# Stick-breaking attention: high and low value parts stacked in one stationary operand, output halves added afterwards, suffix triangle matmuls issued per bank

A Trainium2 kernel in raw Bass, reviewed for correctness before it was run.

## The reference

~~~python
import math
import jax, jax.numpy as jnp
from jax import lax
import numpy as np
D_MODEL = 1024
BATCH = 1
SEQ = 512
DEPTH = 1
CHUNK = 64
N_META = 16
SB_HEADS = 4
SB_HEAD_DIM = 64
SB_WIDTH = SB_HEADS * SB_HEAD_DIM
SSM_WIDTH = D_MODEL // 2
SSM_GROUP = 16
SSM_GROUPS = SSM_WIDTH // SSM_GROUP
SSM_STATE = 64
FFN_DIM = ((8 * D_MODEL // 3 + 127) // 128) * 128
CONV_WIDTH = 3
Q_BLOCK = 128
N_BRANCH = 2
IN_WIDTH = 3 * SB_WIDTH + SSM_WIDTH + N_BRANCH * D_MODEL
RMS_EPS = 1e-6
DT_MIN = 1e-3
DT_MAX = 1e-1
A_RE_MAX = -1e-4
kernel_name = "hybrid_stickbreak_s5_convffn"
def rmsnorm(x, g):
    xf = x.astype(jnp.float32)
    y = xf * lax.rsqrt(jnp.mean(xf * xf, axis=-1, keepdims=True) + RMS_EPS)
    return (y * g.astype(jnp.float32)).astype(x.dtype)
def stick_breaking_attention(q, k, v):
    b, l, h, dh = q.shape
    nb = l // Q_BLOCK
    q = q.transpose(0, 2, 1, 3)
    k = k.transpose(0, 2, 1, 3)
    v = v.transpose(0, 2, 1, 3)
    scale = dh ** -0.5
    ar = jnp.arange(Q_BLOCK)
    tri = (ar[:, None] >= ar[None, :]).astype(jnp.float32)
    def pair(p):
        def step(carry, s):
            acc, out, out_lo = carry
            second = s > p
            i = jnp.where(second, nb - 1 - p, p)
            j = jnp.where(second, nb - 1 - p - (s - p - 1), p - s)
            fresh = (s == 0) | (s == p + 1)
            acc = jnp.where(fresh, 0.0, acc)
            out = jnp.where(fresh, 0.0, out)
            qb = lax.dynamic_slice_in_dim(q, i * Q_BLOCK, Q_BLOCK, axis=2)
            kb = lax.dynamic_slice_in_dim(k, j * Q_BLOCK, Q_BLOCK, axis=2)
            vb = lax.dynamic_slice_in_dim(v, j * Q_BLOCK, Q_BLOCK, axis=2)
            z = jnp.einsum('bhqd,bhkd->bhqk', qb, kb) * scale
            mask = (j * Q_BLOCK + ar)[None, :] < (i * Q_BLOCK + ar)[:, None]
            log_keep = jnp.where(mask, jax.nn.log_sigmoid(-z), 0.0)
            rev = jnp.einsum('bhqk,kj->bhqj', log_keep, tri)
            attn = jnp.exp(jnp.where(mask, z + rev + acc[..., None], -jnp.inf))
            out = out + jnp.einsum('bhqk,bhkd->bhqd', attn, vb)
            acc = acc + jnp.sum(log_keep, axis=-1)
            out_lo = jnp.where(s == p, out, out_lo)
            return (acc, out, out_lo), None
        init = (jnp.zeros((b, h, Q_BLOCK), jnp.float32),
                jnp.zeros((b, h, Q_BLOCK, dh), jnp.float32),
                jnp.zeros((b, h, Q_BLOCK, dh), jnp.float32))
        (_, out_hi, out_lo), _ = lax.scan(step, init, jnp.arange(nb + 1))
        return out_lo, out_hi
    lo, hi = lax.map(pair, jnp.arange(nb // 2))
    blocks = jnp.concatenate([lo, hi[::-1]], axis=0)
    return blocks.transpose(1, 0, 3, 2, 4).reshape(b, l, h * dh)
def s5_ssm(u, a_re, a_im, log_step, b_re, b_im, c_re, c_im, d_skip):
    lam_re = jnp.minimum(a_re, A_RE_MAX)
    lam_im = a_im
    step = jnp.exp(log_step)[:, None]
    mag = jnp.exp(lam_re * step)
    abar_re = mag * jnp.cos(lam_im * step)
    abar_im = mag * jnp.sin(lam_im * step)
    den = lam_re * lam_re + lam_im * lam_im
    nr = abar_re - 1.0
    f_re = (nr * lam_re + abar_im * lam_im) / den
    f_im = (abar_im * lam_re - nr * lam_im) / den
    bbar_re = f_re[:, :, None] * b_re - f_im[:, :, None] * b_im
    bbar_im = f_re[:, :, None] * b_im + f_im[:, :, None] * b_re
    bu_re = jnp.einsum('blgh,gph->blgp', u, bbar_re)
    bu_im = jnp.einsum('blgh,gph->blgp', u, bbar_im)
    def combine(e1, e2):
        a1r, a1i, x1r, x1i = e1
        a2r, a2i, x2r, x2i = e2
        return (a2r * a1r - a2i * a1i,
                a2r * a1i + a2i * a1r,
                a2r * x1r - a2i * x1i + x2r,
                a2r * x1i + a2i * x1r + x2i)
    ar = jnp.broadcast_to(abar_re, bu_re.shape)
    ai = jnp.broadcast_to(abar_im, bu_re.shape)
    _, _, xr, xi = lax.associative_scan(combine, (ar, ai, bu_re, bu_im), axis=1)
    y = (jnp.einsum('blgp,ghp->blgh', xr, c_re)
         - jnp.einsum('blgp,ghp->blgh', xi, c_im)
         + d_skip * u)
    return y
def causal_dwconv(x, w, bias):
    l = x.shape[1]
    xp = jnp.pad(x, ((0, 0), (CONV_WIDTH - 1, 0), (0, 0)))
    return sum(xp[:, j:j + l] * w[j] for j in range(CONV_WIDTH)) + bias
def hybrid_layer(h, norm1_g, w_in, q_norm_g, k_norm_g, ssm_a_re, ssm_a_im, ssm_log_step,
                 ssm_b_re, ssm_b_im, ssm_c_re, ssm_c_im, ssm_d, w_glu, b_glu,
                 w_attn_proj, w_ssm_proj, w_o, norm2_g, w_up, conv_w, conv_b, w_down):
    b, l, _ = h.shape
    f32 = jnp.float32
    xn = rmsnorm(h, norm1_g)
    proj = xn @ w_in
    q, k, v, u, gates = jnp.split(
        proj, [SB_WIDTH, 2 * SB_WIDTH, 3 * SB_WIDTH, 3 * SB_WIDTH + SSM_WIDTH], axis=-1)
    q = rmsnorm(q.reshape(b, l, SB_HEADS, SB_HEAD_DIM), q_norm_g).astype(f32)
    k = rmsnorm(k.reshape(b, l, SB_HEADS, SB_HEAD_DIM), k_norm_g).astype(f32)
    v = v.reshape(b, l, SB_HEADS, SB_HEAD_DIM).astype(f32)
    attn = stick_breaking_attention(q, k, v).astype(h.dtype)
    uf = u.astype(f32).reshape(b, l, SSM_GROUPS, SSM_GROUP)
    y = s5_ssm(uf, ssm_a_re.astype(f32), ssm_a_im.astype(f32), ssm_log_step.astype(f32),
               ssm_b_re.astype(f32), ssm_b_im.astype(f32), ssm_c_re.astype(f32),
               ssm_c_im.astype(f32), ssm_d.astype(f32)).reshape(b, l, SSM_WIDTH)
    g = jax.nn.gelu(y)
    ssm = (g * jax.nn.sigmoid(g @ w_glu.astype(f32) + b_glu.astype(f32))).astype(h.dtype)
    gate_a, gate_s = jnp.split(gates, N_BRANCH, axis=-1)
    mixed = (jax.nn.sigmoid(gate_a) * (attn @ w_attn_proj)
             + jax.nn.sigmoid(gate_s) * (ssm @ w_ssm_proj))
    h = h + mixed @ w_o
    xn = rmsnorm(h, norm2_g)
    up = causal_dwconv(xn @ w_up, conv_w, conv_b)
    gate_f, val_f = jnp.split(up, 2, axis=-1)
    h = h + (jax.nn.silu(gate_f) * val_f) @ w_down
    return h
def setup_inputs(seed: int = 0) -> dict:
    key = jax.random.key(seed)
    ks = jax.random.split(key, 24)
    f32 = jnp.float32
    nrm = lambda k, shape, s: (jax.random.normal(k, shape, f32) * s).astype(f32)
    n_idx = jnp.arange(SSM_STATE, dtype=f32)
    log_step = jax.random.uniform(ks[8], (DEPTH, SSM_GROUPS), f32,
                                  math.log(DT_MIN), math.log(DT_MAX))
    return {
        "x": nrm(ks[0], (BATCH, SEQ, D_MODEL), 1.0),
        "meta_tokens": nrm(ks[1], (N_META, D_MODEL), 1.0),
        "norm1_g": 1.0 + nrm(ks[2], (DEPTH, D_MODEL), 0.01),
        "w_in": nrm(ks[3], (DEPTH, D_MODEL, IN_WIDTH), D_MODEL ** -0.5),
        "q_norm_g": 1.0 + nrm(ks[4], (DEPTH, SB_HEAD_DIM), 0.01),
        "k_norm_g": 1.0 + nrm(ks[5], (DEPTH, SB_HEAD_DIM), 0.01),
        "ssm_a_re": -0.5 * (1.0 + nrm(ks[6], (DEPTH, SSM_GROUPS, SSM_STATE), 0.01)),
        "ssm_a_im": math.pi * n_idx + nrm(ks[7], (DEPTH, SSM_GROUPS, SSM_STATE), 0.01),
        "ssm_log_step": log_step,
        "ssm_b_re": nrm(ks[9], (DEPTH, SSM_GROUPS, SSM_STATE, SSM_GROUP), (2 * SSM_GROUP) ** -0.5),
        "ssm_b_im": nrm(ks[10], (DEPTH, SSM_GROUPS, SSM_STATE, SSM_GROUP), (2 * SSM_GROUP) ** -0.5),
        "ssm_c_re": nrm(ks[11], (DEPTH, SSM_GROUPS, SSM_GROUP, SSM_STATE), (2 * SSM_STATE) ** -0.5),
        "ssm_c_im": nrm(ks[12], (DEPTH, SSM_GROUPS, SSM_GROUP, SSM_STATE), (2 * SSM_STATE) ** -0.5),
        "ssm_d": nrm(ks[13], (DEPTH, SSM_GROUPS, SSM_GROUP), 1.0),
        "w_glu": nrm(ks[14], (DEPTH, SSM_WIDTH, SSM_WIDTH), SSM_WIDTH ** -0.5),
        "b_glu": nrm(ks[15], (DEPTH, SSM_WIDTH), 0.01),
        "w_attn_proj": nrm(ks[16], (DEPTH, SB_WIDTH, D_MODEL), SB_WIDTH ** -0.5),
        "w_ssm_proj": nrm(ks[17], (DEPTH, SSM_WIDTH, D_MODEL), SSM_WIDTH ** -0.5),
        "w_o": nrm(ks[18], (DEPTH, D_MODEL, D_MODEL), D_MODEL ** -0.5),
        "norm2_g": 1.0 + nrm(ks[19], (DEPTH, D_MODEL), 0.01),
        "w_up": nrm(ks[20], (DEPTH, D_MODEL, 2 * FFN_DIM), D_MODEL ** -0.5),
        "conv_w": nrm(ks[21], (DEPTH, CONV_WIDTH, 2 * FFN_DIM), CONV_WIDTH ** -0.5),
        "conv_b": nrm(ks[22], (DEPTH, 2 * FFN_DIM), 0.01),
        "w_down": nrm(ks[23], (DEPTH, FFN_DIM, D_MODEL), FFN_DIM ** -0.5),
    }
def reference(x, meta_tokens, norm1_g, w_in, q_norm_g, k_norm_g, ssm_a_re, ssm_a_im, ssm_log_step,
              ssm_b_re, ssm_b_im, ssm_c_re, ssm_c_im, ssm_d, w_glu, b_glu,
              w_attn_proj, w_ssm_proj, w_o, norm2_g, w_up, conv_w, conv_b, w_down):
    b = x.shape[0]
    l_real = N_META + x.shape[1]
    l_pad = -(-l_real // (2 * Q_BLOCK)) * (2 * Q_BLOCK)
    meta = jnp.broadcast_to(meta_tokens[None].astype(x.dtype), (b, N_META, D_MODEL))
    h = jnp.concatenate([meta, x], axis=1)
    h = jnp.pad(h, ((0, 0), (0, l_pad - l_real), (0, 0)))
    for i in range(DEPTH):
        h = hybrid_layer(h, norm1_g[i], w_in[i], q_norm_g[i], k_norm_g[i],
                         ssm_a_re[i], ssm_a_im[i], ssm_log_step[i],
                         ssm_b_re[i], ssm_b_im[i], ssm_c_re[i], ssm_c_im[i], ssm_d[i],
                         w_glu[i], b_glu[i], w_attn_proj[i], w_ssm_proj[i], w_o[i],
                         norm2_g[i], w_up[i], conv_w[i], conv_b[i], w_down[i])
    return h[:, N_META:l_real]
_drawn_inputs = setup_inputs
def setup_inputs(seed=0):
    import zlib
    import numpy as np
    out = dict(_drawn_inputs(seed))
    spreads = {}
    factors = {'norm1_g': 8.0,
     'q_norm_g': 8.0,
     'k_norm_g': 8.0,
     'ssm_a_re': 64.0,
     'ssm_a_im': 40.408,
     'ssm_log_step': 40.328,
     'ssm_b_re': 57.776,
     'ssm_b_im': 57.92,
     'ssm_c_re': 57.32,
     'ssm_c_im': 57.576,
     'b_glu': 58.151,
     'norm2_g': 31.598,
     'conv_b': 32.596}
    for name, (base, spread) in spreads.items():
        noise = np.random.default_rng([zlib.crc32(name.encode()), seed]).standard_normal(out[name].shape)
        drawn = base * np.exp(spread * noise) if base else spread * noise
        out[name] = __import__('jax').numpy.asarray(drawn.astype(out[name].dtype))
    for name, factor in factors.items():
        out[name] = (out[name] * factor).astype(out[name].dtype)
    return out
~~~

## The kernel before

This version passed the check below.

Parts that the change does not touch are left out, as marked.

~~~python
from contextlib import ExitStack
import concourse.bass as bass
from concourse import mybir
F32 = mybir.dt.float32
F32R = mybir.dt.float32r
BF16 = mybir.dt.bfloat16
ALU = mybir.AluOpType
ACT = mybir.ActivationFunctionType
P = 128
D = 1024
SEQ = 512
META = 16
L = META + SEQ
LATE0 = 12
LL = L - LATE0
HL, HLL = L // 2, LL // 2
KD = D // P
HEADS, DH = 4, 64
SBW = HEADS * DH
SW = 512
GROUPS, GH, ST = 32, 16, 64
KS = SW // P
PAIRS = GROUPS // 2
FFN = 2816
KF = FFN // P
EPS = 1e-6
TT_ROWS = 88
NTT = L // TT_ROWS
T8 = 8
NC = L // T8
RP = PAIRS // 4
ROUNDS = 4
UT = 11
NEG = -1e30
TWO_PI = 6.283185307179586
# ... lines 36 to 38 left out
ROUND_MAGIC = 12582912.0
PI_BELOW = 3.1415925
A_RE_MAX = -1e-4
BC_DMAS = 6
PAR_DMAS = 9
STK_DMAS = 4
Q_LAST = 512
(S_STEP, S_MAG, S_SIN, S_SINH, S_COS, S_TH, S_LST, S_LRE, S_N, S_FR, S_FI, S_D2, S_D4, S_DEN, S_NR,
 S_T1, S_T2) = range(17)
U_SSM, U_K, U_V, U_Q, U_GATE, U_GLU, U_PROJ, U_WO, U_UP, U_DOWN, U_END = \
    0, 4, 6, 8, 10, 26, 28, 36, 44, 88, 104
KEY0 = (0, 128, 256, 384, 400)
REGIONS = ((0, 0, 0, 12, 256), (0, 244, 1, 128, 256),
           (1, 0, 0, 256, 528), (2, 0, 1, 256, 528),
           (3, 0, 2, 256, 528), (3, 272, 3, 384, 528), (3, 416, 4, 512, 528))
BANK_COLS = (372, 272, 272, 432)
BANK_OFF = (0, 372, 644, 916)
ATT_COLS = 1348
AB = 4
BANKS = (2, 3, 0, 1)
Q_SPLIT = 256
STEPS = {0: [("spread", 0), ("columns", 0), ("small", 0)],
         1: [("columns", 1), ("powers", 0)], 2: [("b_factor", 0)], 5: [("norm", 0), ("prep", 0)],
         6: [("norm", 1), ("turn_v", 0)], 7: [("turn_v", 1), ("turns", 0), ("state", 0)],
         8: [("prep", 1)], 9: [("norm", 2), ("readout", 0)],
         10: [("norm", 3), ("state", 1)], 11: [("prep", 2)], 12: [("readout", 1)],
         13: [("state", 2)], 14: [("prep", 3)], 15: [("readout", 2)],
         16: [("state", 3)], 17: [("readout", 3)],
         18: [("scores", 0)], 19: [("suffix", 0)], 20: [("values", 0), ("scores", 1)],
         21: [("suffix", 1)], 22: [("values", 1), ("scores", 2), ("gelu", 0)],
         23: [("suffix", 2), ("gelu", 1)], 24: [("values", 2), ("scores", 3)],
         25: [("suffix", 3)], 26: [("values", 3)]}
MOVES = {2: [("u_write", 0)], 3: [("u_write", 1)], 4: [("u_write", 2), ("u_read", 0)],
         5: [("u_write", 3), ("u_read", 1)], 6: [("toep", 0)], 10: [("y_write", 0), ("toep", 1)],
         11: [("u_read", 2)], 13: [("y_write", 1), ("toep", 2)], 14: [("u_read", 3)],
         16: [("y_write", 2), ("toep", 3)], 19: [("y_write", 3)], 20: [("y_read", 0)]}
ROW_ARE, ROW_AIM, ROW_STEP, ROW_SKIP = 0, 32, 64, 96
COL_CW, COL_CB, COL_N2, COL_BG, COL_QG, COL_KG, NCOLS = 0, 132, 176, 184, 188, 189, 190
def norm_of(i):
    return (True, i, U_K + i) if i < 2 else (False, i - 2, U_Q + i - 2)
def gate_of(unit):
    return unit - U_GATE
def is_gate(unit):
    return U_GATE <= unit < U_GLU
def bank_cols(b):
    return slice(BANK_OFF[b], BANK_OFF[b] + BANK_COLS[b])
def shared_queries(region, other):
    return max(region[3], other[3]), min(region[4], other[4])
def hybrid_trunk(nc, x, meta_tokens, norm1_g, w_in, q_norm_g, k_norm_g, ssm_a_re, ssm_a_im,
                 ssm_log_step, ssm_b_re, ssm_b_im, ssm_c_re, ssm_c_im, ssm_d, w_glu, b_glu,
                 w_attn_proj, w_ssm_proj, w_o, norm2_g, w_up, conv_w, conv_b, w_down, out):
    u_dram = nc.dram_tensor("u_dram", (SW, T8, NC), F32, kind="Internal").ap()
    y_dram = nc.dram_tensor("y_dram", (SW, T8, NC), F32, kind="Internal").ap()
    ctx = ExitStack()
    with ctx:
        def alloc(stack, name, shape, dt=F32):
            return stack.enter_context(nc.sbuf_tensor(name, shape, dt))
        def sb(name, shape, dt=F32):
            return alloc(ctx, name, shape, dt)
        def sem(name):
            return ctx.enter_context(nc.semaphore(name))
        ps = ctx.enter_context(nc.psum_tensor("ps", [P, 8, 512], F32))
# ... lines 101 to 115 left out
        start.close()
        mix = ExitStack()
        gates = alloc(mix, "gates", [P, 16 * LL])
        ta, tb, sq0, sq1 = (gates[:, 16 * LL - (i + 1) * L:16 * LL - i * L] for i in range(4))
        sq = [sq0, sq1]
        hout_end = 16 * LL - 4 * L
        HOUT = 2 * RP * (T8 + 1) * GH
        vT = [gates[:, i * L:(i + 1) * L] for i in range(2)]
        gate = [gates[:, i * LL:(i + 1) * LL] for i in range(16)]
        qk = ExitStack()
        qT = alloc(qk, "qT", [P, 2, L])
        kT = alloc(qk, "kT", [P, 2, L])
        qk.close()
        ma = [alloc(mix, f"ma{i}", [P, LL]) for i in range(2)]
        mb = [alloc(mix, f"mb{i}", [P, LL]) for i in range(2)]
        pad = alloc(mix, "pad", [P, 4 * (L - LL)])
        vh = alloc(mix, "vh", [P, 5, SBW], F32R)
        vl = alloc(mix, "vl", [P, 5, SBW], F32R)
        atth = alloc(mix, "atth", [P, 2, LL], F32R)
        attl = alloc(mix, "attl", [P, 2, LL], F32R)
        blocks = alloc(mix, "blocks", [P, P])
        negtri = alloc(mix, "negtri", [P, P], F32R)
        negones = alloc(mix, "negones", [P, P], F32R)
        ident_bf = alloc(mix, "ident_bf", [P, P], BF16)
        mask = alloc(mix, "mask", [P, P], BF16)
        mask_last = alloc(mix, "mask_last", [P, META], BF16)
        g1 = alloc(mix, "g1", [P, KD])
        early = ExitStack()
        turning = ExitStack()
        uy = alloc(turning, "uy", [P, 2, T8, NC])
# ... lines 146 to 256 left out
        v_t = sem("v_t")
        vh_set = sem("vh_set")
        vl_set = sem("vl_set")
        sq_ready = sem("sq_ready")
        ss_ps = sem("ss_ps")
# ... lines 262 to 269 left out
        z_ps = sem("z_ps")
        z_part = sem("z_part")
        z_abs = sem("z_abs")
        z_ln = sem("z_ln")
        soft_set = sem("soft_set")
        soft_hi = sem("soft_hi")
        soft_lo = sem("soft_lo")
        suf_ps = sem("suf_ps")
        prob_set = sem("prob_set")
        prob_hi = sem("prob_hi")
        prob_lo = sem("prob_lo")
        av_ps = sem("av_ps")
        ath_set = sem("ath_set")
        atl_set = sem("atl_set")
        gate_raw = sem("gate_raw")
        gate_set = sem("gate_set")
        gh_set = sem("gh_set")
        gl_set = sem("gl_set")
        glu_sig = sem("glu_sig")
        glu_val = sem("glu_val")
        sh_set = sem("sh_set")
        sl_set = sem("sl_set")
        m_gated = sem("m_gated")
        m_sum = sem("m_sum")
        mh_set = sem("mh_set")
# ... lines 295 to 309 left out
        act_p = sem("act_p")
        ah_set = sem("ah_set")
        al_set = sem("al_set")
        y_add = sem("y_add")
        yt_ps = sem("yt_ps")
        yt_set = sem("yt_set")
        out_done = [sem(f"out_done{i}") for i in range(2)]
        act_link = sem("act_link")
        dve_link = sem("dve_link")
        pool_link = sem("pool_link")
        def psum2(bank, width, part=slice(0, P)):
            return ps[part, bank:bank + 2, 0:width]
        def halves(ap, width):
            return ap.rearrange("p (b c) -> p b c", c=width)
        def linker(eng, link):
            count = [0]
            def wait_for(ins):
                count[0] += 1
                ins.then_inc(link, 1)
                eng.wait_ge(link, count[0])
            return wait_for
        def both(ap):
            return ap[:, 0], ap[:, 1]
        def cmul(eng, link, o, a, b, t):
            link(eng.tensor_tensor(o[0], a[0], b[0], ALU.mult))
            link(eng.tensor_tensor(t, a[1], b[1], ALU.mult))
            link(eng.tensor_tensor(o[0], o[0], t, ALU.subtract))
            link(eng.tensor_tensor(o[1], a[0], b[1], ALU.mult))
            link(eng.tensor_tensor(t, a[1], b[0], ALU.mult))
            link(eng.tensor_tensor(o[1], o[1], t, ALU.add))
        def extend_turns(eng, link, j, t):
            n = 1 << j
# ... lines 342 to 358 left out
        def _(sp):
            def in_cols(c0):
                return w_in[0].rearrange("(k p) c -> p k c", p=P)[:, :, c0:c0 + P]
            def load(slot, parts):
                at = 0
                for src in parts:
                    n = src.shape[1] * src.shape[2]
                    sp.dma_start(raw[slot][:, at:at + n].rearrange("p (k c) -> p k c", c=src.shape[2]),
                                 src).then_inc(raw_in[slot], 16)
                    at += n
            def halved(src):
                k = src.shape[1]
                return [src[:, 0:(k + 1) // 2, :], src[:, (k + 1) // 2:k, :]]
# ... lines 372 to 418 left out
            for dst, src in rows:
                sp.dma_start(dst, src).then_inc(par_in, 16)
            def u_write(r):
                sp.wait_ge(drained, r + 1)
                sp.dma_start(u_dram[r * P:(r + 1) * P], uy[:, r % 2]).then_inc(u_out[r], 16)
            def u_read(r):
# ... lines 425 to 428 left out
                for j in range(T8):
                    p0 = GH * (T8 - 1 - j)
                    sp.dma_start(uc[p0:p0 + GH, r % 2], src[j]).then_inc(u_in[r], 16)
            def toep_move(r):
                move_taps(sp, r)
# ... lines 434 to 474 left out
        def _(pool):
# ... lines 476 to 599 left out
            for m in range(KD):
# ... lines 601 to 603 left out
                else:
                    pool.wait_ge(h_acc, m)
                    pool.tensor_tensor(acc[:], acc[:], sqh[m % 2][:], ALU.add).then_inc(h_acc, 1)
            def product(f, s):
                pool.wait_ge(silu_a, f + 1)
# ... lines 609 to 615 left out
        def _(act):
# ... lines 617 to 639 left out
            for k in range(KD):
                act.wait_ge(xt_ps, k + 1)
                act.activation(halves(hT[:, k], HL), psum2(4 + 2 * (k % 2), HL), ACT.Copy)\
                    .then_inc(xt_copied, 1)
                act.activation(halves(xh[:, k], HL), psum2(4 + 2 * (k % 2), HL), ACT.Copy,
                               scale=g1[:, k:k + 1]).then_inc(xh_set, 1)
                if k == 4:
# ... lines 647 to 667 left out
                is_k, t, _ = norm_of(i)
                w = L if is_k else LL
                act.wait_ge(ss_v, i + 1)
                link(act.activation(ta[:, 0:w], tb[:, 0:w], ACT.Ln))
                act.activation(ta[:, 0:w], ta[:, 0:w], ACT.Exp, scale=-0.5).then_inc(rs_a, 1)
            def prep(r):
                act.wait_ge(g_t, r + 1)
                for c in range(2):
                    ins = act.activation(win[:, c], ps[:, 4 + c, :], ACT.Copy)
                ins.then_inc(win_set, 1)
            def turn_v(t):
                act.wait_ge(v_t, t + 1)
                c0 = P * t
                act.activation(vh[:, 0:4, c0:c0 + P],
                               ps[:, 4, :].rearrange("p (k c) -> p k c", c=P), ACT.Copy)
                act.activation(vh[:, 4, c0:c0 + P], ps[:, 5, 0:P], ACT.Copy).then_inc(vh_set, 1)
            def readout(r):
                act.preload_act_table_set("gelu_apprx_tanh_and_others")
                act.wait_ge(y_ps, r + 1)
                if r:
                    act.wait_ge(y_out[r - 1], 16 * T8)
                act.activation(yg[:].rearrange("p (i g) c -> p g i c", g=2),
                               psum2(6, HL).rearrange("p g (i c) -> p g i c", c=NC),
                               ACT.Gelu_apprx_tanh).then_inc(yg_set, 1)
                act.preload_act_table_set("natural_log_exp_and_others")
                if r == ROUNDS - 1:
                    act.wait_ge(qz_zero, 1)
                    head_k(0)
                    head_q(0)
                    head_q(1)
            def head_k(t):
                act.wait_ge(normed, 4)
                if t:
                    act.wait_ge(z_ps, 2 * t)
                act.activation(kh[:], kT[:, t], ACT.Copy).then_inc(kh_set, 1)
            def head_q(h):
                if h >= 2:
                    act.wait_ge(z_ps, h - 1)
                part = slice(DH * (h % 2), DH * (h % 2) + DH)
                act.activation(qzh[h % 2][part, :], qT[part, h // 2, 0:LL], ACT.Copy)\
                    .then_inc(qh_set, 1)
            def scores(h):
                for two in (BANKS[0:2], BANKS[2:4]):
                    for b in two:
                        act.wait_ge(z_abs, AB * h + BANKS.index(b) + 1)
                        o = bank_cols(b)
                        ins = act.activation(aw[:, o], aw[:, o], ACT.Exp)
                    link(ins)
                    for b in two:
                        o = bank_cols(b)
                        act.activation(aw[:, o], aw[:, o], ACT.Ln, bias=1.0).then_inc(z_ln, 1)
                if h:
                    act.wait_ge(av_ps, h)
                for n, b in enumerate(BANKS):
                    act.wait_ge(soft_set, AB * h + n + 1)
                    act.activation(awh[:, bank_cols(b)], aw[:, bank_cols(b)], ACT.Copy)\
                        .then_inc(soft_hi, 1)
            def suffix(h):
# ... lines 726 to 729 left out
                act.wait_ge(suf_ps, h + 1)
                act.wait_ge(soft_lo, AB * h + AB)
                for b in range(AB):
                    act.activation(aw[:, bank_cols(b)], ps[:, 4 + b, 0:BANK_COLS[b]], ACT.Exp)\
                        .then_inc(prob_set, 1)
                for b in range(AB):
                    act.wait_ge(prob_set, AB * h + b + 1)
                    act.activation(awh[:, bank_cols(b)], aw[:, bank_cols(b)], ACT.Copy)\
                        .then_inc(prob_hi, 1)
                if h == HEADS - 1:
                    act.preload_act_table_set("sigmoid_and_others")
            def values(h):
                act.wait_ge(av_ps, h + 1)
                part = slice(DH * (h % 2), DH * (h % 2) + DH)
                act.activation(atth[part, h // 2, 0:Q_SPLIT - LATE0],
                               ps[part, 4, 0:Q_SPLIT - LATE0], ACT.Copy)
                act.activation(atth[part, h // 2, Q_SPLIT - LATE0:LL], ps[part, 5, 0:L - Q_SPLIT],
                               ACT.Copy).then_inc(ath_set, 1)
            def gelu(i):
                if i == 0:
                    act.wait_ge(y_in, 16)
                for r in (2 * i, 2 * i + 1):
                    act.activation(gh[:, r].rearrange("p (c j) -> p c j", j=T8),
                                   yT[:, r].rearrange("p j c -> p c j"), ACT.Copy)\
                        .then_inc(gh_set, 1)
            steps = {"spread": spread, "norm": norm, "prep": prep, "readout": readout,
                     "scores": scores,
                     "suffix": suffix, "values": values, "gelu": gelu, "turn_v": turn_v}
            def evacuate(unit):
                if unit >= U_GLU:
                    act.wait_ge(unit_done, unit + 1)
                    for mm in range(2):
# ... lines 762 to 764 left out
                        act.activation(halves(gt[mm][:], HL), psum2(2 * mm, HL), ACT.Sigmoid,
                                       bias=cols[:, COL_BG + m:COL_BG + m + 1])\
                           .then_inc(glu_sig, 1)
                    act.wait_ge(av_ps, HEADS)
                    for mm in range(2):
                        m = 2 * (unit - U_GLU) + mm
                        act.wait_ge(glu_val, m + 1)
                        act.activation(sh[:, m], gt[mm][:], ACT.Copy).then_inc(sh_set, 1)
            def open_gates(m):
                if m == 0:
# ... lines 775 to 789 left out
            def mixed_hi(m):
                act.wait_ge(m_sum, m + 1)
                act.activation(mh[:, m], ma[m % 2][:], ACT.Copy).then_inc(mh_set, 1)
            open_gates(0)
            open_gates(1)
# ... lines 795 to 802 left out
            for m in range(KD):
# ... lines 804 to 809 left out
                if m >= 2:
                    act.wait_ge(h_acc, m - 1)
                act.activation(sqh[m % 2][:], hT[:, m, LATE0:L], ACT.Square).then_inc(h_sq, 1)
            split(U_UP + 1, 1, KD)
            act.preload_act_table_set("natural_log_exp_and_others")
# ... lines 815 to 819 left out
            def cast_product(f, s):
                act.wait_ge(act_p, f + 1)
                act.activation(ah[:, bass.ds(f, 1), :].rearrange("p a c -> p (a c)"), cv[s][:, 1],
                               ACT.Copy).then_inc(ah_set, 1)
            def up(f, s, tiles=KD):
                for part in range(2):
# ... lines 826 to 847 left out
            def turned(m, s, stored):
# ... lines 849 to 851 left out
                act.activation(yt[s][:], ps[:, 4 + s, :].rearrange("p (t c) -> p t c", c=P),
                               ACT.Copy).then_inc(yt_set, 1)
            def down(m, stored, s):
                for half in range(2):
# ... lines 856 to 867 left out
        def _(dve):
# ... lines 869 to 980 left out
            def spread(_):
                dve.wait_ge(rb_ps, 1)
                dve.tensor_scalar(halves(kT[:, 0], HL), psum2(6, HL), 1.0 / D, EPS, ALU.mult,
                                  ALU.add).then_inc(rb_v, 1)
                dve.wait_ge(rb_a, 1)
                newton(rb[:], kT[:, 0], kT[:, 1]).then_inc(rb_set, 1)
# ... lines 987 to 1000 left out
            def norm(i):
# ... lines 1002 to 1006 left out
                dve.tensor_scalar(halves(tb[:, 0:2 * w], w), psum2(4, w), 1.0 / DH, EPS, ALU.mult,
                                  ALU.add).then_inc(ss_v, 1)
                dve.wait_ge(rs_a, i + 1)
                link(newton(ta[:, 0:2 * w], tb[:, 0:2 * w], sq[i % 2][:, 0:2 * w],
# ... lines 1011 to 1025 left out
            def state(r):
                pr = slice(r * RP, (r + 1) * RP)
                cos, sin = rot[:, 0, pr, :], rot[:, 1, pr, :]
                re, im = (ps[:, 4 + c, 0:RP * NC].rearrange("p (r c) -> p r c", c=NC)
# ... lines 1030 to 1040 left out
                dve.wait_ge(st_read, r + 1)
                dve.tensor_tensor(m[0], m[0], m[1], ALU.add)
                link(dve.tensor_tensor(m[2], m[2], m[3], ALU.subtract))
                dec = decay[:, pr, :].rearrange("p r c -> p (r c)")
                dve.tensor_tensor_scan(flat[1], dec, flat[0], 0.0, ALU.mult, ALU.add)
                link(dve.tensor_tensor_scan(flat[3], dec, flat[2], 0.0, ALU.mult, ALU.add))
                dve.tensor_tensor(m[0], m[1], cos, ALU.mult)
                link(dve.tensor_tensor(m[2], m[3], sin, ALU.mult))
                if r:
                    dve.wait_ge(y_ps, r)
                def forward(c, op):
                    return dve.tensor_tensor(xst[:, c, :, 1:NC], m[0][:, :, 0:NC - 1],
                                             m[2][:, :, 0:NC - 1], op)
                link(forward(0, ALU.subtract))
                dve.tensor_tensor(m[0], m[3], cos, ALU.mult)
                link(dve.tensor_tensor(m[2], m[1], sin, ALU.mult))
                forward(1, ALU.add).then_inc(st_set, 1)
            def turn_v(t):
                dve.wait_ge(vh_set, t + 1)
                c = slice(P * t, P * t + P)
                dve.tensor_tensor(vl[:, 0:4, c], ps[:, 4, :].rearrange("p (k c) -> p k c", c=P),
                                  vh[:, 0:4, c].bitcast(F32), ALU.subtract)
                dve.tensor_tensor(vl[:, 4, c], ps[:, 5, 0:P], vh[:, 4, c].bitcast(F32),
                                  ALU.subtract).then_inc(vl_set, 1)
            def readout(r):
                if r == ROUNDS - 1:
                    head_k(0)
                    head_q(0)
                    head_q(1)
            def head_k(t):
                dve.wait_ge(kh_set, t + 1)
                dve.tensor_tensor(kl[:], kT[:, t], kh[:].bitcast(F32), ALU.subtract)\
                   .then_inc(kl_set, 1)
            def head_q(h):
                dve.wait_ge(qh_set, h + 1)
                part = slice(DH * (h % 2), DH * (h % 2) + DH)
                dve.tensor_tensor(qzl[h % 2][part, :], qT[part, h // 2, 0:LL],
                                  qzh[h % 2][part, :].bitcast(F32), ALU.subtract)\
                   .then_inc(ql_set, 1)
            def scores(h):
                def soft_part(n):
                    dve.wait_ge(soft_hi, AB * h + n + 1)
                    o = bank_cols(BANKS[n])
                    dve.tensor_tensor(awl[:, o], aw[:, o], awh[:, o].bitcast(F32), ALU.subtract)\
                       .then_inc(soft_lo, 1)
                dve.wait_ge(z_part, h + 1)
                if h:
                    dve.wait_ge(prob_lo, AB * h)
                for two in (BANKS[0:2], BANKS[2:4]):
                    if two == BANKS[2:4]:
                        dve.wait_ge(z_ps, h + 1)
                    for b in two:
                        z = ps[:, 4 + b, 0:BANK_COLS[b]]
                        ins = dve.tensor_scalar(aw[:, bank_cols(b)], z, 0.0, None, ALU.min)
                    link(ins)
                    for b in two:
                        o = bank_cols(b)
                        dve.scalar_tensor_tensor(aw[:, o], aw[:, o], 2.0,
                                                 ps[:, 4 + b, 0:BANK_COLS[b]],
                                                 ALU.mult, ALU.subtract).then_inc(z_abs, 1)
                for n, b in enumerate(BANKS):
                    dve.wait_ge(z_ln, AB * h + n + 1)
                    o = bank_cols(b)
                    dve.scalar_tensor_tensor(aw[:, o], ps[:, 4 + b, 0:BANK_COLS[b]], 0.0,
                                             aw[:, o], ALU.max, ALU.add).then_inc(soft_set, 1)
                    if n >= 2:
                        soft_part(n - 2)
                for n in (AB - 2, AB - 1):
                    soft_part(n)
            def suffix(h):
                if h == 1:
                    head_k(1)
                    head_q(2)
                    head_q(3)
                for b in range(AB):
                    dve.wait_ge(prob_hi, AB * h + b + 1)
                    o = bank_cols(b)
                    dve.tensor_tensor(awl[:, o], aw[:, o], awh[:, o].bitcast(F32), ALU.subtract)\
                       .then_inc(prob_lo, 1)
            def values(h):
                dve.wait_ge(ath_set, h + 1)
                part = slice(DH * (h % 2), DH * (h % 2) + DH)
                for b, a, e in ((4, 0, Q_SPLIT - LATE0), (5, Q_SPLIT - LATE0, LL)):
                    ins = dve.tensor_tensor(attl[part, h // 2, a:e], ps[part, b, 0:e - a],
                                            atth[part, h // 2, a:e].bitcast(F32), ALU.subtract)
                ins.then_inc(atl_set, 1)
            def token_order(ap):
                return ap.rearrange("p j c -> p c j")
            def by_chunk(ap):
                return ap.rearrange("p (c j) -> p c j", j=T8)
            def gelu(i):
                for r in (2 * i, 2 * i + 1):
                    dve.wait_ge(gh_set, r + 1)
                    dve.tensor_tensor(by_chunk(gl[:, r]), token_order(yT[:, r]),
                                      by_chunk(gh[:, r]).bitcast(F32), ALU.subtract)\
                       .then_inc(gl_set, 1)
            def glu(unit):
                tiles = [2 * (unit - U_GLU) + mm for mm in range(2)]
                for mm, m in enumerate(tiles):
                    dve.wait_ge(glu_sig, m + 1)
                    dve.tensor_tensor(by_chunk(gt[mm][:]), by_chunk(gt[mm][:]),
                                      token_order(yT[:, m]), ALU.mult).then_inc(glu_val, 1)
                for mm, m in enumerate(tiles):
                    dve.wait_ge(sh_set, m + 1)
                    dve.tensor_tensor(sl[:, m], gt[mm][:], sh[:, m].bitcast(F32), ALU.subtract)\
                       .then_inc(sl_set, 1)
            def evacuate(unit):
# ... lines 1148 to 1219 left out
            for m in range(KD):
                unit = U_WO + m
                dve.wait_ge(unit_done, unit + 1)
                dve.tensor_tensor(halves(hT[:, m, LATE0:L], HLL), psum2(4 + 2 * (m % 2), HLL),
                                  halves(hT[:, m, LATE0:L], HLL), ALU.add).then_inc(h_set, 1)
                if m < KD - 1:
                    split(unit + 2, unit % 2, KD)
# ... lines 1227 to 1237 left out
            def product_lo(f, s_):
                dve.wait_ge(ah_set, f + 1)
                at = bass.ds(f, 1)
                dve.tensor_tensor(al[:, at, :].rearrange("p a c -> p (a c)"), cv[s_][:, 1],
                                  ah[:, at, :].bitcast(F32).rearrange("p a c -> p (a c)"),
                                  ALU.subtract).then_inc(al_set, 1)
            def up(f, s_, tiles=KD):
                for part in range(2):
# ... lines 1246 to 1272 left out
            def down(m, s_):
# ... lines 1274 to 1279 left out
                dve.tensor_tensor(yo[s_][:], ps[:, s_, :],
                                  hT[:, bass.ds(m, 1), META:L].rearrange("p a c -> p (a c)"),
                                  ALU.add).then_inc(y_add, 1)
            down(0, 0)
            down(1, 1)
# ... lines 1285 to 1290 left out
        def _(pe):
# ... lines 1292 to 1297 left out
            def wtile(slot, i, n=1):
                return [w[slot][:, i * P:(i + n) * P] for w in (hi, lo)]
            def product(slot, tile0, count, bank, width, pair, col0, ready=None, first=0,
                        stride=1, total=None):
                total = count if total is None else total
# ... lines 1303 to 1400 left out
            def turn_v(t):
# ... lines 1402 to 1405 left out
                ins.then_inc(v_t, 1)
            used45 = [(xt_copied, KD), (xh_set, KD)]
            used67 = [(xt_copied, KD), (xh_set, KD)]
            def scores(h):
                pe.wait_ge(kl_set, h // 2 + 1)
                pe.wait_ge(ql_set, h + 1)
                for bank in BANKS:
                    if bank == 0:
                        ins.then_inc(z_part, 1)
                        for s_, n in used45:
                            pe.wait_ge(s_, n)
                    mine = [g for g in REGIONS if g[0] == bank]
                    for n, (_, c0, kb, q0, q1) in enumerate(mine):
                        for i, (kk, qq) in enumerate(((kh, qzh), (kh, qzl), (kl, qzh))):
                            ins = pe.matmul(ps[:, 4 + bank, c0:c0 + q1 - q0],
                                            kk[:, KEY0[kb]:KEY0[kb] + P],
                                            qq[h % 2][:, q0 - LATE0:q1 - LATE0],
                                            start=n == 0 and i == 0, stop=False,
                                            skip_group_check=True)
                        if kb == 4:
                            ins = pe.matmul(ps[:, 4 + bank, c0:c0 + META], ident_bf[:],
                                            mask_last[:], start=False, stop=True,
                                            skip_group_check=True)
                        elif q0 < KEY0[kb] + P:
                            n_ = KEY0[kb] + P - q0
                            ins = pe.matmul(ps[:, 4 + bank, c0:c0 + n_], ident_bf[:],
                                            mask[:, P - n_:P], start=False, stop=True,
                                            skip_group_check=True)
                ins.then_inc(z_ps, 1)
            def soft_cols(part, region, q0, q1):
                a = BANK_OFF[region[0]] + region[1] + q0 - region[3]
                return part[:, a:a + q1 - q0]
            def suffix(h):
                pe.wait_ge(soft_lo, AB * h + AB)
                for g in REGIONS:
                    for part in (awh, awl):
                        ins = pe.matmul(ps[:, 4 + g[0], g[1]:g[1] + g[4] - g[3]], negtri[:],
                                        soft_cols(part, g, g[3], g[4]), start=False, stop=True,
                                        skip_group_check=True)
                    for later in REGIONS:
                        q0, q1 = shared_queries(g, later)
                        if later[2] > g[2] and q0 < q1:
                            o = g[1] + q0 - g[3]
                            for part in (awh, awl):
                                ins = pe.matmul(ps[:, 4 + g[0], o:o + q1 - q0], negones[:],
                                                soft_cols(part, later, q0, q1), start=False,
                                                stop=True, skip_group_check=True)
                ins.then_inc(suf_ps, 1)
            def values(h):
                if h == 0:
                    pe.wait_ge(vl_set, 2)
                pe.wait_ge(prob_lo, AB * h + AB)
                t = h // 2
                for low, bank, origin in ((True, 4, LATE0), (False, 5, Q_SPLIT)):
                    mine = [g for g in REGIONS if (g[4] == Q_SPLIT) == low]
                    for n, g in enumerate(mine):
                        a = BANK_OFF[g[0]] + g[1]
                        for i, (vv, ww) in enumerate(((vh, awh), (vh, awl), (vl, awh))):
                            ins = pe.matmul(ps[:, bank, g[3] - origin:g[4] - origin],
                                            vv[:, g[2], t * P:(t + 1) * P],
                                            ww[:, a:a + g[4] - g[3]], start=n == 0 and i == 0,
                                            stop=n == len(mine) - 1 and i == 2,
                                            skip_group_check=True)
                ins.then_inc(av_ps, 1)
            steps = {"spread": spread, "columns": columns,
                     "norm": norm, "prep": prep, "state": state, "readout": readout,
                     "scores": scores, "suffix": suffix, "values": values, "turn_v": turn_v}
            def run(name, i):
                if name == "scores" and i == 0:
                    pe.wait_ge(masks_set, 4)
                if (name in ("norm", "turn_v", "prep", "state")
                        or (name, i) == ("columns", 0)):
                    for s_, n in used45:
                        pe.wait_ge(s_, n)
                if name in ("spread", "prep", "readout", "scores") or (name, i) == ("columns", 1):
# ... lines 1481 to 1483 left out
                if name == "spread":
                    used67[:] = [(rb_v, 1)]
                if name == "columns" and i == 0:
                    used45[:] = [(ct_set, 1)]
                if name == "columns" and i == 1:
                    used67[:] = [(cols_set, 1)]
                if name == "norm":
                    used45[:] = [(ss_v, i + 1)]
                if name == "turn_v":
                    used45[:] = [(vl_set, i + 1)]
                if name == "prep":
                    used45[:] = [(win_set, i + 1)]
                    used67[:] = [(kern_set, i + 1)]
                if name == "state":
                    used45[:] = [(st_read, i + 1)]
                if name == "readout":
                    used67[:] = [(yg_set, i + 1)]
                if name == "values":
                    used45[:] = [(atl_set, i + 1)]
                    used67[:] = []
            def left(unit):
                if unit < U_GATE:
                    return drained, unit + 1
                if is_gate(unit):
                    return gate_raw, gate_of(unit) + 1
                return glu_sig, 2 * (unit - U_GLU) + 2
            for unit in range(U_PROJ):
                slot = unit % 2
                glu = U_GLU <= unit
                pe.wait_ge(lo_ready, unit + 1)
                if unit == 0:
# ... lines 1515 to 1517 left out
                if glu:
                    pe.wait_ge(*left(unit - 1))
                bank = 2 * slot
                x_pair = (xh, xl)
                if glu:
# ... lines 1523 to 1525 left out
                else:
                    ready = x_ready if unit == 0 else None
                    width, col0 = (HL, 0) if unit < U_Q else (HLL, LATE0)
                    ins = product(slot, 0, KD, bank, width, x_pair, col0, ready=ready)
                ins.then_inc(unit_done, 1)
                for name, i in STEPS.get(unit, []):
                    if name in steps:
                        run(name, i)
            def attention_part(m):
                pe.wait_ge(lo_ready, U_PROJ + m + 1)
                if m == 0:
                    pe.wait_ge(atl_set, HEADS)
                if m == 1:
                    pe.wait_ge(*left(U_PROJ - 1))
# ... lines 1540 to 1542 left out
            def space_part(m):
                product(m % 2, 2, KS, 6 - 4 * (m % 2), HLL, (sh, sl), LATE0).then_inc(unit_done, 1)
            attention_part(0)
            attention_part(1)
# ... lines 1547 to 1613 left out
_INS = ["x", "meta_tokens", "norm1_g", "w_in", "q_norm_g", "k_norm_g", "ssm_a_re", "ssm_a_im",
        "ssm_log_step", "ssm_b_re", "ssm_b_im", "ssm_c_re", "ssm_c_im", "ssm_d", "w_glu", "b_glu",
        "w_attn_proj", "w_ssm_proj", "w_o", "norm2_g", "w_up", "conv_w", "conv_b", "w_down"]
def kernel(**inputs):
# ... lines 1618 to 1623 left out
    for name in _INS:
        a = _np.ascontiguousarray(inputs[name])
        arrays[f"in_{name}_dram"] = a
        args.append(nc.dram_tensor(f"in_{name}_dram", a.shape, _mybir.dt.from_np(a.dtype),
                                   kind="ExternalInput").ap())
    args.append(nc.dram_tensor("out_0_dram", (1, SEQ, D), F32, kind="ExternalOutput").ap())
# ... lines 1630 to 1632 left out
~~~

## The change

The value product used three matmuls per region: high by high, high by low and low by high. The change stores each head's high and low value parts side by side in `v2`, so one matmul gives the high-part result on partitions 0–63 and the low-part result on 64–127, and two matmuls per region suffice. ScalarE moves the lower half into `aw`, VectorE adds the two halves into a free stretch of `aw`, and the sum is split into `atth` and `attl`. PSUM is released at the sum instead of at the split, and the suffix triangle is applied to each whole bank at once.

~~~diff
--- before.py
+++ after.py
@@ -56,8 +56,10 @@
 ATT_COLS = 1348
 AB = 4
 BANKS = (2, 3, 0, 1)
 Q_SPLIT = 256
+VALUE_SPANS = ((4, LATE0, Q_SPLIT), (5, Q_SPLIT, L))
+ATT_SUM = 600
 STEPS = {0: [("spread", 0), ("columns", 0), ("small", 0)],
          1: [("columns", 1), ("powers", 0)], 2: [("b_factor", 0)], 5: [("norm", 0), ("prep", 0)],
          6: [("norm", 1), ("turn_v", 0)], 7: [("turn_v", 1), ("turns", 0), ("state", 0)],
          8: [("prep", 1)], 9: [("norm", 2), ("readout", 0)],
@@ -128,10 +130,9 @@
         qk.close()
         ma = [alloc(mix, f"ma{i}", [P, LL]) for i in range(2)]
         mb = [alloc(mix, f"mb{i}", [P, LL]) for i in range(2)]
         pad = alloc(mix, "pad", [P, 4 * (L - LL)])
-        vh = alloc(mix, "vh", [P, 5, SBW], F32R)
-        vl = alloc(mix, "vl", [P, 5, SBW], F32R)
+        v2 = alloc(mix, "v2", [P, 5, HEADS, 2 * DH], F32R)
         atth = alloc(mix, "atth", [P, 2, LL], F32R)
         attl = alloc(mix, "attl", [P, 2, LL], F32R)
         blocks = alloc(mix, "blocks", [P, P])
         negtri = alloc(mix, "negtri", [P, P], F32R)
@@ -278,8 +279,10 @@
         prob_set = sem("prob_set")
         prob_hi = sem("prob_hi")
         prob_lo = sem("prob_lo")
         av_ps = sem("av_ps")
+        av_low = sem("av_low")
+        av_sum = sem("av_sum")
         ath_set = sem("ath_set")
         atl_set = sem("atl_set")
         gate_raw = sem("gate_raw")
         gate_set = sem("gate_set")
@@ -318,8 +321,12 @@
         dve_link = sem("dve_link")
         pool_link = sem("pool_link")
         def psum2(bank, width, part=slice(0, P)):
             return ps[part, bank:bank + 2, 0:width]
+        def turned_v():
+            return [(k0, k1, ps[:, bank, 0:(k1 - k0) * P]
+                     .rearrange("p (k h d) -> p k h d", h=2, d=DH))
+                    for bank, k0, k1 in ((4, 0, 4), (5, 4, 5))]
         def halves(ap, width):
             return ap.rearrange("p (b c) -> p b c", c=width)
         def linker(eng, link):
             count = [0]
@@ -676,12 +683,11 @@
                     ins = act.activation(win[:, c], ps[:, 4 + c, :], ACT.Copy)
                 ins.then_inc(win_set, 1)
             def turn_v(t):
                 act.wait_ge(v_t, t + 1)
-                c0 = P * t
-                act.activation(vh[:, 0:4, c0:c0 + P],
-                               ps[:, 4, :].rearrange("p (k c) -> p k c", c=P), ACT.Copy)
-                act.activation(vh[:, 4, c0:c0 + P], ps[:, 5, 0:P], ACT.Copy).then_inc(vh_set, 1)
+                for k0, k1, src in turned_v():
+                    ins = act.activation(v2[:, k0:k1, 2 * t:2 * t + 2, 0:DH], src, ACT.Copy)
+                ins.then_inc(vh_set, 1)
             def readout(r):
                 act.preload_act_table_set("gelu_apprx_tanh_and_others")
                 act.wait_ge(y_ps, r + 1)
                 if r:
@@ -740,12 +746,15 @@
                     act.preload_act_table_set("sigmoid_and_others")
             def values(h):
                 act.wait_ge(av_ps, h + 1)
                 part = slice(DH * (h % 2), DH * (h % 2) + DH)
-                act.activation(atth[part, h // 2, 0:Q_SPLIT - LATE0],
-                               ps[part, 4, 0:Q_SPLIT - LATE0], ACT.Copy)
-                act.activation(atth[part, h // 2, Q_SPLIT - LATE0:LL], ps[part, 5, 0:L - Q_SPLIT],
-                               ACT.Copy).then_inc(ath_set, 1)
+                for bank, q0, q1 in VALUE_SPANS:
+                    ins = act.activation(aw[0:DH, q0 - LATE0:q1 - LATE0],
+                                         ps[DH:2 * DH, bank, 0:q1 - q0], ACT.Copy)
+                ins.then_inc(av_low, 1)
+                act.wait_ge(av_sum, h + 1)
+                act.activation(atth[part, h // 2, :], aw[part, ATT_SUM:ATT_SUM + LL], ACT.Copy)\
+                   .then_inc(ath_set, 1)
             def gelu(i):
                 if i == 0:
                     act.wait_ge(y_in, 16)
                 for r in (2 * i, 2 * i + 1):
@@ -1056,13 +1065,13 @@
                 link(dve.tensor_tensor(m[2], m[1], sin, ALU.mult))
                 forward(1, ALU.add).then_inc(st_set, 1)
             def turn_v(t):
                 dve.wait_ge(vh_set, t + 1)
-                c = slice(P * t, P * t + P)
-                dve.tensor_tensor(vl[:, 0:4, c], ps[:, 4, :].rearrange("p (k c) -> p k c", c=P),
-                                  vh[:, 0:4, c].bitcast(F32), ALU.subtract)
-                dve.tensor_tensor(vl[:, 4, c], ps[:, 5, 0:P], vh[:, 4, c].bitcast(F32),
-                                  ALU.subtract).then_inc(vl_set, 1)
+                h = slice(2 * t, 2 * t + 2)
+                for k0, k1, src in turned_v():
+                    ins = dve.tensor_tensor(v2[:, k0:k1, h, DH:2 * DH], src,
+                                            v2[:, k0:k1, h, 0:DH].bitcast(F32), ALU.subtract)
+                ins.then_inc(vl_set, 1)
             def readout(r):
                 if r == ROUNDS - 1:
                     head_k(0)
                     head_q(0)
@@ -1117,13 +1126,19 @@
                     o = bank_cols(b)
                     dve.tensor_tensor(awl[:, o], aw[:, o], awh[:, o].bitcast(F32), ALU.subtract)\
                        .then_inc(prob_lo, 1)
             def values(h):
+                dve.wait_ge(av_low, h + 1)
+                part = slice(DH * (h % 2), DH * (h % 2) + DH)
+                for bank, q0, q1 in VALUE_SPANS:
+                    ins = dve.tensor_tensor(aw[part, ATT_SUM + q0 - LATE0:ATT_SUM + q1 - LATE0],
+                                            ps[0:DH, bank, 0:q1 - q0],
+                                            aw[0:DH, q0 - LATE0:q1 - LATE0], ALU.add)
+                ins.then_inc(av_sum, 1)
+                dve.wait_ge(av_sum, h + 1)
                 dve.wait_ge(ath_set, h + 1)
-                part = slice(DH * (h % 2), DH * (h % 2) + DH)
-                for b, a, e in ((4, 0, Q_SPLIT - LATE0), (5, Q_SPLIT - LATE0, LL)):
-                    ins = dve.tensor_tensor(attl[part, h // 2, a:e], ps[part, b, 0:e - a],
-                                            atth[part, h // 2, a:e].bitcast(F32), ALU.subtract)
+                ins = dve.tensor_tensor(attl[part, h // 2, :], aw[part, ATT_SUM:ATT_SUM + LL],
+                                        atth[part, h // 2, :].bitcast(F32), ALU.subtract)
                 ins.then_inc(atl_set, 1)
             def token_order(ap):
                 return ap.rearrange("p j c -> p c j")
             def by_chunk(ap):
@@ -1436,13 +1451,13 @@
                 a = BANK_OFF[region[0]] + region[1] + q0 - region[3]
                 return part[:, a:a + q1 - q0]
             def suffix(h):
                 pe.wait_ge(soft_lo, AB * h + AB)
+                for b in range(AB):
+                    for part in (awh, awl):
+                        pe.matmul(ps[:, 4 + b, 0:BANK_COLS[b]], negtri[:], part[:, bank_cols(b)],
+                                  start=False, stop=True, skip_group_check=True)
                 for g in REGIONS:
-                    for part in (awh, awl):
-                        ins = pe.matmul(ps[:, 4 + g[0], g[1]:g[1] + g[4] - g[3]], negtri[:],
-                                        soft_cols(part, g, g[3], g[4]), start=False, stop=True,
-                                        skip_group_check=True)
                     for later in REGIONS:
                         q0, q1 = shared_queries(g, later)
                         if later[2] > g[2] and q0 < q1:
                             o = g[1] + q0 - g[3]
@@ -1454,18 +1469,16 @@
             def values(h):
                 if h == 0:
                     pe.wait_ge(vl_set, 2)
                 pe.wait_ge(prob_lo, AB * h + AB)
-                t = h // 2
-                for low, bank, origin in ((True, 4, LATE0), (False, 5, Q_SPLIT)):
-                    mine = [g for g in REGIONS if (g[4] == Q_SPLIT) == low]
+                for bank, q0, q1 in VALUE_SPANS:
+                    mine = [g for g in REGIONS if q0 <= g[3] and g[4] <= q1]
                     for n, g in enumerate(mine):
                         a = BANK_OFF[g[0]] + g[1]
-                        for i, (vv, ww) in enumerate(((vh, awh), (vh, awl), (vl, awh))):
-                            ins = pe.matmul(ps[:, bank, g[3] - origin:g[4] - origin],
-                                            vv[:, g[2], t * P:(t + 1) * P],
+                        for i, ww in enumerate((awh, awl)):
+                            ins = pe.matmul(ps[:, bank, g[3] - q0:g[4] - q0], v2[:, g[2], h, :],
                                             ww[:, a:a + g[4] - g[3]], start=n == 0 and i == 0,
-                                            stop=n == len(mine) - 1 and i == 2,
+                                            stop=n == len(mine) - 1 and i == 1,
                                             skip_group_check=True)
                 ins.then_inc(av_ps, 1)
             steps = {"spread": spread, "columns": columns,
                      "norm": norm, "prep": prep, "state": state, "readout": readout,
@@ -1498,9 +1511,9 @@
                     used45[:] = [(st_read, i + 1)]
                 if name == "readout":
                     used67[:] = [(yg_set, i + 1)]
                 if name == "values":
-                    used45[:] = [(atl_set, i + 1)]
+                    used45[:] = [(av_sum, i + 1)]
                     used67[:] = []
             def left(unit):
                 if unit < U_GATE:
                     return drained, unit + 1
~~~

## The check

The check is the build for the chip, then a run in the instruction-level simulator with its race detector on. The run must end, and the outputs must be finite and agree with the reference within bounds. The ways it can end:

A. it passes
B. a data race: two accesses to the same memory (SBUF, PSUM or DRAM) that nothing orders, a PSUM bank conflict among them
C. a semaphore race: a wait that different increments can meet, or an increment or clear that is not ordered with a wait and can change what the wait sees
D. deadlock or hang: instructions wait on each other for ever, whether the build finds the cycle, the simulator stops, or the run times out
E. NaN or inf turns up in an output or on the way
F. wrong values: finite, but they differ from the reference by more than the check allows
G. a read of memory that was never written or still holds another tile's data, or an access out of bounds
H. the build refuses the kernel: no space, an operand or instruction that the hardware rules do not allow, or a check of the builder such as low-precision accumulation
I. the chip stops the program with an error

## The review, before the run

**Suffix per bank.** The regions tile each bank without gap or overlap: 244+128=372, 272, 272, and 272+144+16=432. These equal `BANK_COLS`, and `bank_cols(b)` matches `soft_cols` over the same regions. `negtri` is the same for every region. `ins` ends on a `negones` matmul, the last in PE order, so `suf_ps` is sound.

**Value matmuls.** `VALUE_SPANS` selects two regions for bank 4 and five for bank 5, as before. The first region of each bank covers its full width (244 and 272 columns), so the single `start` is right. The extra low-by-low term does no harm to accuracy.

**`v2` layout.** The `(k h d)` split of the transposed PSUM tile matches `v2[:, k, 2t+h, d]`. There are three free dims per operand, which fits. ScalarE writes the first 64 columns, VectorE waits `vh_set` and writes the other 64, and PE waits `vl_set` 2. The size is unchanged at 2560 columns.

**Partition shifts.** ScalarE reads 64–127 and writes 0–63. The VectorE add takes both inputs at partition 0, only one of them from SBUF, and writes `part`. The `attl` subtract has both SBUF inputs at the same start. All of this is legal.

**PSUM banks 4 and 5.** ScalarE's reads are ordered before VectorE's by `av_low`. PE waits `av_sum` through `used45` before it writes bank 4 again. Banks 6 and 7 are separate. `attention_part(0)` still waits `atl_set` 4.

**Counts.** `av_low`, `av_sum`, `ath_set` and `atl_set` each rise once per head, the first three against waits of `h + 1`. The new ScalarE wait on VectorE could hang at unit 26 only if the two engines ordered `values(3)` and the GLU evacuation differently. The `act.wait_ge(av_ps, HEADS)` inside the evacuation suggests that evacuation comes first, which then has to hold on both engines.

**`aw`, start of reuse.** Old probability reads end before `prob_lo`. PE waits for that before `av_ps`, so ScalarE's write to columns 0–515 is ordered. VectorE's write to 600–1115 follows through `av_low`. The two ranges are disjoint and inside 1348.

**`aw`, end of reuse: least trusted.** The last reader is VectorE's `attl` subtract over `aw[part, 600:1116]`, which increments `atl_set`. The next step on the same engine, in the same unit, is `scores(h+1)`. Its first writes are bank 2 at columns 644–915 and bank 3 at 916–1347, so they overlap the read on 644–1115.

The waits between them are `z_part` and `prob_lo, AB * h`. `prob_lo` precedes `values(h)`. PE raises `z_part` before it takes the `used45` wait, and that wait is now `av_sum`, which also precedes the `attl` read. `kl_set` and `ql_set` date from earlier steps. Nothing waits on `atl_set`, so only program order separates the read from the overwrite.

This kernel guards such same-engine write-after-read pairs elsewhere. `link(forward(0, ALU.subtract))` exists only so that `m[0]` and `m[2]` can be rewritten. The `prob_lo` self-wait protects the earlier `aw` readers. The new reader has no counterpart. In-order hardware may be harmless here, but a detector that wants completion before reuse will report it. It would affect heads 0, 1 and 2. The later columns 600–643 are covered by the `link(ins)` after the first half.

**Second doubt: later tenants of `aw`.** `act.wait_ge(av_ps, HEADS)` before `sh` is written suggests that `sh`/`sl` take over attention storage. Previously `aw` was dead by `av_ps` 4. Now `values(3)` still writes and reads it after that point. If `sh` or `sl` overlaps `aw`, ScalarE and VectorE collide there. The allocations are not shown, so this stays open.

**Numerics and uninitialised reads.** Both halves of every column are written before they are read. No new NaN source appears.

Chances: A 0.36, B 0.50, C 0.01, D 0.04, E 0.01, F 0.04, G 0.01, H 0.03, I 0.00.

Forecast: B

## The result

The version failed with a data race.

~~~text
RaceCondition: Single-core race (core 0)
WRITE(aw) without proper synchronization with prior op READ(aw) which is DVE instruction #268, but this WRITE is only synchronized with DVE instructions through #267.
Prior Instruction I-2158 : DVE TensorTensor wait:S[ath_set]>=1 out=[dt.float32r@attl_set:[[1032, 64], [1, 516]]] in=[dt.float32@aw_set+600:[[1348, 64], [1, 516]], dt.float32@atth_set:[[1032, 64], [1, 516]]] op=AluOpType.subtract  update:S[atl_set]++1
Current Instruction I-2161 : DVE TensorScalarPtr wait:S[prob_lo]>=4 out=[dt.float32@aw_set+644:[[1348, 128], [1, 272]]] in=[dt.float32@ps_set+3072:[[4096, 128], [1, 272]], 0] op0=AluOpType.min reverse0=False op1=AluOpType.bypass reverse1=False apply_transpose=False is_tensor_scalar_addr=False is_scalar_tensor_tensor=False is_tensor_tensor_scan=False negate_second_output=False 
~~~

## The repair

A later version passed the same check. Against the failing version:

~~~diff
--- before.py
+++ after.py
@@ -1089,18 +1089,19 @@
             def scores(h):
                 def soft_part(n):
                     dve.wait_ge(soft_hi, AB * h + n + 1)
                     o = bank_cols(BANKS[n])
                     dve.tensor_tensor(awl[:, o], aw[:, o], awh[:, o].bitcast(F32), ALU.subtract)\
                        .then_inc(soft_lo, 1)
                 dve.wait_ge(z_part, h + 1)
                 if h:
                     dve.wait_ge(prob_lo, AB * h)
+                    dve.wait_ge(atl_set, h)
                 for two in (BANKS[0:2], BANKS[2:4]):
                     if two == BANKS[2:4]:
                         dve.wait_ge(z_ps, h + 1)
                     for b in two:
                         z = ps[:, 4 + b, 0:BANK_COLS[b]]
                         ins = dve.tensor_scalar(aw[:, bank_cols(b)], z, 0.0, None, ALU.min)
                     link(ins)
                     for b in two:
                         o = bank_cols(b)
~~~

## Why

**The fault.** In the failing version `values(h)` on VectorE ends with a subtract that reads `aw[part, ATT_SUM:ATT_SUM + LL]`. With `ATT_SUM = 600` and `LL = 516` that is columns 600–1115. The subtract raises `atl_set`. For heads 0 to 2 the next step on the same engine, in the same unit, is `scores(h+1)` (`20: [("values", 0), ("scores", 1)]`). Its first write is `dve.tensor_scalar(aw[:, bank_cols(b)], z, 0.0, None, ALU.min)` with `b = 2`, which covers columns 644–915. All 272 of those columns lie inside the range being read. No wait between the two depends on the subtract.

**The message.** The prior instruction waits `S[ath_set]>=1`, so it belongs to `values(0)`. It reads `aw` from element 600, 516 columns on 64 partitions, which are 0–63. The current instruction waits `S[prob_lo]>=4`, and `AB * h` is 4 only for `scores(1)`. It writes 272 columns from 644 on 128 partitions.

**The waits in between.** `prob_lo` reaches 4 before `values(0)` begins. PE raises `z_part` before it takes the `used45` waits, so `z_part` follows PE's value matmuls but carries nothing of VectorE's value step. VectorE's own `dve.wait_ge(av_sum, h + 1)` covers the two additions, which come just before the subtract. That fits "only synchronized with DVE instructions through #267" with the read at #268. The output does not print #267, so calling it the second addition is an inference from code order.

**Why the old version passed.** Its `attl` subtract read PSUM and `atth`, not `aw`. VectorE's last reads of `aw` for a head were the `awl` subtracts in `suffix`, and `dve.wait_ge(prob_lo, AB * h)` covers those. The change added a later reader of `aw` and left that guard as it was.

**The repair.** One line does it: `dve.wait_ge(atl_set, h)`, under `if h:` and ahead of the first `ALU.min`. `atl_set` rises once per head, on the subtract itself. The value `h` is therefore reached only when the subtract of `values(h - 1)` has completed. That increment comes earlier in the same engine's order, so the wait can always be met. Head 0 has no earlier value step and needs no such wait. ScalarE's writes to `aw` in `scores` follow `z_abs`, which VectorE raises after the new wait, so they are covered too. This is a real completion wait on the missing edge, not a way to silence the check.

**What has no part in it.** The `v2` stacking, the per-bank suffix matmuls, the partition shift and the two-matmul value product all stand unchanged in the passing version. So does `used45[:] = [(av_sum, i + 1)]`. Putting `atl_set` back there would not cover this write, because `z_part` is raised before that wait (not run).

**Not settled.** The tool printed one pair. The code shows the same order for bank 3 (columns 916–1115) and for the later heads, but no run printed those.

## On a chip

Nothing shown proves harm on a chip. The Trainium skill's VectorE page measures stale reads when a VectorE instruction reads what the one just before it wrote with no semaphore between, and says the pipeline drain is not a data-visibility fence, but it gives no measurement for a write that follows a read of the same bytes on that in-order engine. What is certain is the checker's objection that the order rested on program order alone.

## The review in hindsight

The review found the fault and forecast the right letter. The deciding step was listing the waits between the `attl` subtract and the first `ALU.min` of the next head and dating each one: `prob_lo` precedes `values(h)`, and "PE raises `z_part` before it takes the `used45` wait". From that it concluded "Nothing waits on `atl_set`, so only program order separates the read from the overwrite". The column ranges it gave, 600–1115 read against 644–915 written, are those in the tool's message.

It then asked whether this kernel's checker accepts program order on one engine. It answered from the kernel's own habits: the `link` calls and the existing `prob_lo` self-wait on VectorE. The tool's report bore that answer out.

Its second doubt, that `sh` or `sl` might overlap `aw`, was left open because the allocations are left out above. The repaired version passed without any change there, so no such race was reported.

## What to carry to other kernels

When a buffer that was dead gets new scratch use, find the next writer of those bytes and check that its waits reach the new last reader, not only the old one. An existing guard such as `prob_lo` covers just the readers that precede its increment.

In raw code with explicit semaphores, this race detector wants a completion wait or an explicit drain even when reader and writer are both VectorE instructions. Look for a semaphore that the reader already raises, and check that the count waited for is reached only after that reader has completed.
